# A change to a kernel

A Trainium2 kernel in raw Bass. Each change is traced through the code before it is run; then its result is given, and at the end why.

## The inputs

From the reference program:

~~~python
D_MODEL = 2048
BATCH = 1
SEQ = 1024
DEPTH = 1
DEC_BATCH = 8
DEC_SEQ = 1
PAST_LEN = 256
PAGE_SIZE = 128
SSM_WIDTH = D_MODEL // 2
SSM_GROUP_SIZE = 16
SSM_GROUPS = SSM_WIDTH // SSM_GROUP_SIZE
SSM_STATE = 64
DT_MIN = 1e-3
DT_MAX = 1e-1
SB_HEAD_DIM = 128
SB_WIDTH = D_MODEL // 2
SB_HEADS = SB_WIDTH // SB_HEAD_DIM
SB_SCALE = 1.0 / math.sqrt(SB_HEAD_DIM)
SB_BIAS_LO = -7.0
SB_BIAS_HI = -5.0
Q_BLOCK = 128
RMS_EPS = 1e-6
SPLITS = (SSM_WIDTH, 2 * SSM_WIDTH, 2 * SSM_WIDTH + SB_WIDTH, 2 * SSM_WIDTH + 2 * SB_WIDTH,
          2 * SSM_WIDTH + 3 * SB_WIDTH, 2 * SSM_WIDTH + 4 * SB_WIDTH,
          2 * SSM_WIDTH + 4 * SB_WIDTH + D_MODEL)
N_IN = 2 * SSM_WIDTH + 4 * SB_WIDTH + 2 * D_MODEL
kernel_name = 'hybrid_s5_stickbreaking_gated_step'
~~~

The reference program's inputs, by name, type and shape:

~~~text
x_prompt: float32 [1, 1024, 2048]
x_sample: float32 [8, 1, 2048]
cache_k: float32 [1, 20, 128, 8, 128]
cache_v: float32 [1, 20, 128, 8, 128]
state_ssm_re: float32 [1, 8, 64, 64]
state_ssm_im: float32 [1, 8, 64, 64]
page_table: int32 [8, 2]
norm_g: float32 [1, 2048]
w_in: float32 [1, 2048, 10240]
ssm_A_re: float32 [1, 64, 64]
ssm_A_im: float32 [1, 64, 64]
ssm_log_dt: float32 [1, 64]
ssm_B_re: float32 [1, 64, 64, 16]
ssm_B_im: float32 [1, 64, 64, 16]
ssm_C_re: float32 [1, 64, 16, 64]
ssm_C_im: float32 [1, 64, 16, 64]
ssm_D: float32 [1, 1024]
glu_w: float32 [1, 1024, 1024]
glu_b: float32 [1, 1024]
sb_bias: float32 [1, 8]
w_branch_a: float32 [1, 1024, 2048]
w_branch_b: float32 [1, 1024, 2048]
w_out: float32 [1, 2048, 2048]
norm_f: float32 [2048]
~~~

## The kernel

This version passes the check below. Parts that the changes do not touch are left out, as marked.

~~~python
import math
import numpy as np
import concourse.bass as bass
from concourse import mybir
F32 = mybir.dt.float32
F32R = mybir.dt.float32r
I32 = mybir.dt.int32
ALU = mybir.AluOpType
ACT = mybir.ActivationFunctionType
AX = mybir.AxisListType
P = 128
D_MODEL, SEQ, NEW = 2048, 1024, 8
TOK = SEQ + NEW
WIDTH = D_MODEL // 2
HEADS, HEAD = 8, 128
GROUPS, GC, STATE = 64, 16, 64
N_PAGES, PAGE = 2, 128
KT = D_MODEL // P
CK = 8
FT = WIDTH // P
NB = 3
NC = TOK // NB
CH = 8
NCH = SEQ // CH
HG = 4
EPS = 1e-6
# ... lines 27 to 33 stand in the diff
DVE_A = 176
PRIMED = 1
TILES = 10
CHUNKS = 2 * TILES
PTS = 8 * TILES
U, Q, K, V, ZB, ZA, GB0, GB1, GA0, GA1 = range(TILES)
def weight_column(tile, i):
    at = {U: 0, ZA: 1, Q: 2, K: 3, V: 4, ZB: 5}
    if tile in at:
        return at[tile] * WIDTH + i * P
    base = 6 * WIDTH + (D_MODEL if tile in (GB0, GB1) else 0)
    return base + i * 2 * P + (P if tile in (GA1, GB1) else 0)
class Carve:
    def __init__(self, buf):
        self.buf, self.at = buf, 0
    def take(self, cols, parts=P):
        a = self.buf[0:parts, self.at:self.at + cols]
        self.at += cols
        assert self.at <= WORK, self.at
        return a
class Chain:
    def __init__(self, eng, sem, base=0):
        self.eng, self.sem, self.base, self.n = eng, sem, base, 0
    def __call__(self, *instructions):
        for ins in instructions:
            self.n += 1
            ins.then_inc(self.sem, 1)
        self.eng.wait_ge(self.sem, self.base + self.n)
def build(stack, nc, x_prompt, x_sample, cache_k, cache_v, st_re, st_im, page_table, norm_g, w_in, A_re, A_im, log_dt,
          B_re, B_im, C_re, C_im, Dw, glu_w, glu_b, sb_bias, w_a, w_b, w_out, norm_f,
          y_prompt, y_sample, k_prompt, v_prompt, k_sample, v_sample, re_prompt, im_prompt, re_sample, im_sample):
    def sb(name, shape, dt=F32):
        return nc.alloc_sbuf_tensor(name, shape, dt)
    def sem(name):
        return nc.alloc_semaphore(name)
    def dram(name, shape):
        return nc.dram_tensor(name, shape, F32, kind="Internal").ap()
    x_at = (nc.sbuf_base + 31) // 32 * 32
    XH = sb("x_high", [P, KT, TOK], F32R)
    xl_at = (nc.sbuf_base + 31) // 32 * 32
    XL = sb("x_low", [P, KT, TOK], F32R)
    raw = [sb(f"w_raw{b}", [P, CK, P]) for b in range(2)]
    hi = [sb("w_high0", [P, CK, P], F32R)]
    hi1_at = (nc.sbuf_base + 31) // 32 * 32
    hi.append(sb("w_high1", [P, CK, P], F32R))
# ... lines 79 to 84 left out
    work = sb("work", [P, WORK])
    ident = sb("ident", [P, P])
# ... lines 87 to 103 left out
    B0 = sb("first_inputs", [P, P])[:, :]
    pages = sb("pages", [1, NEW * N_PAGES], I32)
    acc = [nc.alloc_psum_tensor(f"acc{s}", [P, NB, 512], F32) for s in range(2)]
    side = nc.alloc_psum_tensor("side", [P, 2, 512], F32)
# ... lines 108 to 147 left out
    M1 = m_flat[:, 0:512].rearrange("p (g q) -> p g q", g=HG)
    M2 = m_flat[:, 512:1024].rearrange("p (g q) -> p g q", g=HG)
    Kt = m_flat[0:GC, 0:HG * 15 * GC].rearrange("p (g q) -> p g q", g=HG)
    T1, T2 = m_flat[:, 0:512], m_flat[:, 512:1024]
    N1 = c.take(HG * 9 * GC).rearrange("p (g q) -> p g q", g=HG)
    N2 = c.take(HG * 9 * GC).rearrange("p (g q) -> p g q", g=HG)
# ... lines 154 to 164 left out
    Bc, Bm = c.take(HG * GC), c.take(HG * GC)
# ... lines 166 to 172 left out
    B0T = c.take(P)
# ... lines 174 to 189 left out
    gb = [c.take(TOK) for _ in range(2)]
    Zs = c.take(2 * 64)
    rows_o = stage[0][0:NEW, 0:WIDTH]
    one_hot = stage[1][:, 2 * P:4 * P]
    select = nc.alloc_sbuf_tensor_at("row_select", [P, 2 * P], F32R, offset=stage_at + TOK * 4)
    ozs = c.take(HEADS * NEW)
    ysum = gb[0]
    c = Carve(work)
    kv = [c.take(2 * WIDTH) for _ in range(2)]
    qbc = [c.take(WIDTH) for _ in range(2)]
    sz = [c.take(TOK) for _ in range(2)]
    ga = sz
    SLOT, USE = (0, 1, 2, 3, 0, 1, 2, 0), (1, 1, 1, 1, 2, 2, 2, 3)
    SLOT_AT = (0, 2 * WIDTH, 4 * WIDTH, FT * TOK)
    values = [work[:, a:a + 2 * WIDTH] for a in SLOT_AT]
    split_v = nc.alloc_sbuf_tensor_at("values_split", [P, FT * TOK + 2 * WIDTH], F32R, offset=work_at)
    values_lo = [split_v[:, a:a + WIDTH] for a in SLOT_AT]
    values_hi = [split_v[:, a + WIDTH:a + 2 * WIDTH] for a in SLOT_AT]
    c = Carve(gb[1])
    s_z, s_l, s_r = c.take(256, 64), c.take(256, 64), c.take(256, 64)
    c = Carve(work)
    h = c.take(B1 * D_MODEL).rearrange("p (b n) -> p b n", b=B1)
    h2 = over_xh[:, :, EARLY:EARLY + B2 * P].rearrange("p f (b n) -> p f b n", b=B2)
    h8 = over_xl[0:NEW, :, EARLY + P:EARLY + 2 * P]
    nf, junk = over_xl[:, :, EARLY:EARLY + P], over_xl[:, :, EARLY + P:EARLY + 2 * P]
    fresh = EARLY + B2 * P
    split_xl = nc.alloc_sbuf_tensor_at("split_over_x_low", [P, KT, TOK], F32R, offset=xl_at)
    raw4 = [r[:, :, :] for r in raw] + [over_xh[:, CK * n:CK * n + CK, fresh:fresh + P] for n in range(2)]
    hi4 = [b[:, :, :] for b in hi] + [split_xl[:, CK * n:CK * n + CK, fresh:fresh + P] for n in range(2)]
    lo4 = [b[:, :, :] for b in lo] + [split_xl[:, CK * n:CK * n + CK, fresh - P:fresh] for n in range(2)]
    hi4f = [b[:, :, :].bitcast(F32) for b in hi] + [b.bitcast(F32) for b in hi4[2:4]]
    raw_loaded = [sem("raw_loaded0"), sem("raw_loaded1")]
    hi_ready, lo_ready, chunk_used = sem("hi_ready"), sem("lo_ready"), sem("chunk_used")
    stage_ready = [sem("stage_ready0"), sem("stage_ready1")]
    stage_sent = [sem("stage_sent0"), sem("stage_sent1")]
    den_ready, consts_in = sem("den_ready"), sem("consts_in")
    act_chain, pool_consts, br_a, br_b, h_rstd = [sem(s) for s in
        ("act_chain", "pool_consts", "branch_a_used", "branch_b_used", "h_rstd")]
    g_in_rows, xs_in = sem("norm_g_rows_in"), sem("x_new_in")
    pre_mm, xs_sq, xs_hi = sem("prologue_mm"), sem("x_new_squares"), sem("x_new_high")
    gcol_ready = sem("norm_g_col_ready")
    squared, var_ready, std_ready, x_scaled_v, x_tr, x_hi, x_lo = [sem(s) for s in
        ("squares", "variance", "std", "x_scaled_v", "x_transposed", "x_hi", "x_lo")]
    dve_chain, pool_chain = sem("dve_chain"), sem("pool_chain")
    dt_in, par_in, par_mm = sem("log_dt_in"), sem("param_in"), sem("param_transposed")
# ... lines 235 to 240 stand in the diff
        ("s5_u_sent", "s5_ug_in", "s5_yj_sent", "s5_yj_in", "s5_pq_mm", "s5_v_ready", "s5_y_mm",
         "s5_yj_ready", "s5_fin_ready", "s5_p_copied", "s5_scanned", "s5_swapped_in")]
    hn_ready, ys_mm, ys_ready, yt_mm, yt_ready, y_sent, st_sent = [sem(s) for s in
        ("s5_hn_ready", "s5_ys_mm", "s5_ys_ready", "s5_yt_mm", "s5_yt_ready", "s5_y_sent", "s5_state_sent")]
    at_in, v_tr, vtok_ready, k_tr, ktok_ready, new_tr, new_ready, kv_sent = [sem(s) for s in
        ("attn_in", "v_tr", "vtok_ready", "k_tr", "ktok_ready", "new_tr", "new_ready", "kv_sent")]
    sc_mm, z_ready, lr_ready, l_ready, arg_ready, w_ready, w_tr, wt_ready, pv_mm, oz_ready, oz_sent, szb_ready = [sem(s) for s in
        ("score_mm", "z_ready", "lr_ready", "log_ready", "arg_ready", "w_ready", "w_tr", "wt_ready", "pv_mm", "oz_ready",
         "oz_sent", "szb_ready")]
    xa_ready, xb_ready = sem("act_hi_ready"), sem("act_lo_ready")
    tile_in = [sem(f"tile_in{t}") for t in range(FT)]
    y_gelu = sem("y_gelu")
    sz_in, y2_ready = [sem("sz_in0"), sem("sz_in1")], sem("y2_ready")
    pg_in, pg_k, pg_v, q_in = sem("pages_in"), [sem("page_k0"), sem("page_k1")], [sem("page_v0"), sem("page_v1")], [sem("q_in0"), sem("q_in1")]
    zs_part, zs_tr, sarg_ready, sl_ready, sw_ready, sw_tr, swt_ready, spv_mm, ozs_ready = [sem(s) for s in
        ("zs_part", "zs_tr", "sarg_ready", "slog_ready", "sw_ready", "sw_tr", "swt_ready",
         "spv_mm", "ozs_ready")]
    g_in = [sem("gates_in0"), sem("gates_in1")]
    m_in_s = [sem("products_in0"), sem("products_in1")]
    ga_sent = [sem("products_sent0"), sem("products_sent1")]
    o_used = sem("o_slots_used")
    nf_in, h_norm, y_out, new_res = [sem(s) for s in ("norm_f_in", "h_norm", "y_out", "new_residual")]
    x_res = [sem(f"x_res{q}") for q in range(4)]
    raw_more = [sem("raw_loaded2"), sem("raw_loaded3")]
    h_final, h_last = sem("rows_final_dve"), sem("rows_final_act")
    o_ready, o_tr, o_added = [[sem(f"{n}{s}") for s in range(2)] for n in ("out_evacuated", "out_transposed", "out_added")]
    osm_tr = sem("out_new_tr")
    glu_n, br_n = sem("glu_gate"), sem("merged_ready")
    v_weighed, v_sum, v_hi, v_lo = sem("values_weighed"), sem("values_summed"), sem("values_high"), sem("values_low")
    pg_v2, pg_v3 = sem("page_v2"), sem("page_v3")
    GLU0 = FT * CHUNKS
    BR0 = GLU0 + FT
    BRB = BR0 + KT
    OUT0 = BR0 + 2 * KT
    HI_M = 3 * FT + 1
    STORE = (12, 14, 16, 18, 20)
    block = stack.enter_context(nc.Block())
    rawf = [r[:, :, :] for r in raw]
    xres_v = x_prompt[0]
    def f32(ap):
        return ap.bitcast(F32)
    def chunk_of(cn, last):
        if cn < CHUNKS - 4 or not last:
            return cn // 2, cn % 2
        return ((GA0, 0), (GA1, 0), (GA0, 1), (GA1, 1))[cn - (CHUNKS - 4)]
# ... lines 286 to 294 left out
    def _(sp):
# ... lines 296 to 344 left out
        def phase_a(i, last):
# ... lines 346 to 384 left out
            def s5_seeds(hf):
                g0 = i * (2 * HG) + hf * HG
                for dst, src in ((N1, t_n[0]), (N2, t_n[1])):
                    sp.dma_start(dst[:, :, 0:GC], src[:, bass.ds(g0 * GC, HG * GC)].rearrange("p (g c) -> p g c", g=HG)).then_inc(n_in, 16)
            def u_groups():
# ... lines 390 to 393 left out
                rows = t_u.rearrange("(g c) (t j) -> t c g j", c=GC, t=CH)
                for tau in range(CH):
                    sp.dma_start(Ug[tau * GC:(tau + 1) * GC], rows[CH - 1 - tau][:, :, 0:NCH]).then_inc(ug_in, 16)
                us_rows = t_us.rearrange("(f g c) b -> g c f b", f=2, g=HG)
                for g in range(HG):
                    sp.dma_start(us_diag[g * 2 * GC:g * 2 * GC + GC, :, g * NEW:(g + 1) * NEW], us_rows[g]).then_inc(ug_in, 16)
            def y_rows(hf):
                sp.wait_ge(yj_ready, i * 2 + hf + 1)
                rows = t_yj.rearrange("(g c) (t j) -> t c g j", c=GC, t=CH)
                for t in range(CH):
                    sp.dma_start(rows[t][:, hf * HG:(hf + 1) * HG],
                                 xy[t * GC:(t + 1) * GC, hf * 512:(hf + 1) * 512].rearrange("p (g j) -> p g j", g=HG)).then_inc(yj_sent, 16)
# ... lines 406 to 408 left out
            def toeplitz(hf):
                sp.wait_ge(kt_ready, i * 2 + hf + 1)
                sp.wait_ge(kt_pad, i * 2 + hf + 1)
                for tau in range(CH):
                    sp.dma_start(Toep[tau * GC:(tau + 1) * GC], Kt[:, :, tau * GC:(tau + CH) * GC]).then_inc(toep_in, 16)
# ... lines 414 to 686 left out
    def _(act):
# ... lines 688 to 705 left out
        nc.scalar.copy(gcol[:, :], side[:, 1, 0:KT]).then_inc(gcol_ready, 1)
# ... lines 707 to 715 left out
        nc.scalar.copy(XH[:, :, SEQ:TOK], snorm.rearrange("p (b f) -> p f b", f=KT)).then_inc(xs_hi, 1)
# ... lines 717 to 729 left out
        nc.scalar.copy(hi[0][:, :, :], raw[0][:, :, :]).then_inc(hi_ready, 1)
# ... lines 731 to 736 left out
        nc.scalar.copy(S_in.rearrange("p (g b) -> p g b", b=NEW), acc[0][:, 0, :].rearrange("p (b g) -> p g b", b=NEW)).then_inc(s_seed_ready, 1)
        for n in range(KT + 3, KT + 5):
            x_high(n)
        nc.scalar.copy(C_in[0:64].rearrange("p (a n) -> p a n", a=2), side[0:64, :, :]).then_inc(seed_ready, 1)
        for n in range(KT + 5, 2 * KT):
            x_high(n)
        def evacuate(i, t, late=False):
            act.wait_ge(chunk_used, i * CHUNKS + (CHUNKS - 1 if late else 2 * (t + 1)) + PRIMED)
            if t == U:
                act.wait_ge(s5_in, i * 192 + 96)
                nc.scalar.copy(uT.rearrange("p (t b j) -> p b j t", t=CH, b=NB), acc_v(0).rearrange("p b (j t) -> p b j t", t=CH))
                nc.scalar.copy(u_new, acc[0][:, NB - 1, NC - NEW:NC]).then_inc(u_ready, 1)
                return
            if t == ZB:
                act.wait_ge(at_in, i * 48 + 48 + PRIMED)
                nc.scalar.activation(tok3(szb), acc_v(t % 2), ACT.Silu)
                nc.scalar.activation(szb_s[:, bass.ds(i, 1), :], acc[t % 2][:, NB - 1:NB, NC - NEW:NC], ACT.Silu).then_inc(szb_ready, 1)
                return
            s, m = stage_of(t)
            if t == GB0:
                act.wait_ge(at_in, i * 48 + 48 + PRIMED)
            else:
                act.wait_ge(stage_sent[s], i * (48, 64)[s] + (32 if t == GA0 else 16 * m) + PRIMED)
            if t in (Q, K, V):
                nc.scalar.copy(tok3(stage[s][:, :]), acc_v(t % 2)).then_inc(stage_ready[s], 1)
            else:
                nc.scalar.activation(tok3(stage[s][:, :]), acc_v(t % 2), ACT.Silu if t == ZA else ACT.Sigmoid).then_inc(stage_ready[s], 1)
        def split_hi(b, loaded, used):
            act.wait_ge(raw_loaded[b], loaded)
            act.wait_ge(chunk_used, used + PRIMED)
            nc.scalar.copy(hi[b][:, :, :], raw[b][:, :, :]).then_inc(hi_ready, 1)
        def y_high(t):
            act.wait_ge(tile_in[t], 32)
            nc.scalar.copy(XH[:, t, :], f32(XL[:, t, :])).then_inc(xa_ready, 1)
        def phase_a(i, last):
            for p in range(PTS):
                if p % 4 == 0:
                    cn = p // 4 + 1
                    split_hi(cn % 2, i * (CHUNKS * 8) + 16 * (cn // 2) + 16, i * CHUNKS + cn - 1)
                if p % 8 == 0 and 0 < p < 72 and p // 8 - 1 != ZB:
                    evacuate(i, p // 8 - 1)
                if p == (76 if last else 72):
                    evacuate(i, GA0, last)
                if last:
                    for t in range(1, FT):
                        if p == Y_AT[t]:
                            y_high(t)
                if p == ZB_AT:
                    evacuate(i, ZB)
# ... lines 786 to 796 stand in the diff
                        nc.scalar.copy(fo, side[0:HG, 1, 0:P]).then_inc(fin_ready, 1)
                        nc.scalar.copy(xy[:, hf * 512:(hf + 1) * 512], side[:, 0, :]).then_inc(yj_ready, 1)
                    if p == YS[hf]:
                        act.wait_ge(ys_mm, 2 * i + hf + 1)
                        if hf == 1:
                            act.wait_ge(st_sent, i * 320 + 160 + PRIMED)
                        nc.scalar.copy(ysT[:, hf * 64:(hf + 1) * 64], side[0:NEW, 1, 0:64])
                        nc.scalar.copy(SO, side[0:HG * NEW, 0, 0:P]).then_inc(ys_ready, 1)
                if p == YT + 1:
                    act.wait_ge(yt_ready, 2 * i + 2)
                    nc.scalar.activation(xy, xy, ACT.Gelu).then_inc(y_gelu, 1)
                if p == VT:
                    act.wait_ge(v_tr, i + 1)
                    nc.scalar.copy(vtok, side_flat).then_inc(vtok_ready, 1)
                if p == NTR:
                    act.wait_ge(new_tr, i + 1)
                    nc.scalar.copy(smp, side[0:NEW, 0, 0:3 * P]).then_inc(new_ready, 1)
                for qb in range(8):
                    w = P * (qb + 1)
                    if p == EXP[qb]:
                        act.wait_ge(arg_ready, 8 * i + qb + 1 + PRIMED)
                        nc.scalar.activation(zb[qb % 2][:, 0:w], zb[qb % 2][:, 0:w], ACT.Exp).then_inc(w_ready, 1)
                    if p == WT[qb]:
                        act.wait_ge(w_tr, 8 * i + qb + 1)
                        nc.scalar.copy(wT[:, 0:w], side_flat[:, 0:w]).then_inc(wt_ready, 1)
                if last and p == EXP[6]:
                    y_high(0)
                for qb in range(8):
                    w = P * (qb + 1)
                    if p == SC[qb]:
                        act.wait_ge(lr_ready, 8 * i + qb + 1)
                        nc.scalar.activation(lk[:, 0:w], lk[:, 0:w], ACT.Exp).then_inc(act_chain, 1)
                        act.wait_ge(act_chain, 8 * i + qb + 1)
                        nc.scalar.activation(lk[:, 0:w], lk[:, 0:w], ACT.Ln, bias=1.0).then_inc(l_ready, 1)
            evacuate(i, GA1)
        with act.Fori(0, FT - 1) as i:
            phase_a(i, False)
        phase_a(FT - 1, True)
        for f in range(FT):
            split_hi((f + 1) % 2, 16 * ((GLU0 + f + 1) // 2 + 1), GLU0 + f)
            act.wait_ge(chunk_used, GLU0 + f + 1 + PRIMED)
            if f < 2:
                act.wait_ge(stage_sent[f], FT * (48, 64)[f] + PRIMED)
            else:
                act.wait_ge(xb_ready, FT + f - 1)
            nc.scalar.activation(tok3(stage[f % 2][:, :]), acc_v(f % 2), ACT.Sigmoid, bias=glub[:, f:f + 1]).then_inc(glu_n, 1)
            act.wait_ge(y2_ready, f + 1)
            nc.scalar.copy(XH[:, FT + f, :], stage[f % 2][:, :]).then_inc(xa_ready, 1)
        def branch_hi(n):
            split_hi((n + 1) % 2, 16 * ((BR0 + n + 1) // 2 + 1), BR0 + n)
        def o_high(t):
            act.wait_ge(tile_in[t], 48)
            nc.scalar.copy(XH[:, t, 0:SEQ], f32(XL[:, t, 0:SEQ])).then_inc(xa_ready, 1)
        def weigh_second_page(b):
            act.wait_ge((pg_v + [pg_v2, pg_v3])[SLOT[b]], 32 * USE[b])
            for hd in range(HEADS):
                page = values[SLOT[b]][:, WIDTH + hd * HEAD:WIDTH + (hd + 1) * HEAD]
                w = 64 + b * HEADS + hd
                last_op = nc.scalar.mul(page, page, Zs[:, w:w + 1])
            last_op.then_inc(v_weighed, 1)
        def values_high(b):
            act.wait_ge(v_sum, b + 1)
            nc.scalar.copy(values_hi[SLOT[b]], values[SLOT[b]][:, 0:WIDTH]).then_inc(v_hi, 1)
        for n in range(KT):
# ... lines 861 to 868 left out
            if n == 11:
                act.wait_ge(sw_tr, 1)
                nc.scalar.copy(Zs, side[:, 0, 0:N_PAGES * 64]).then_inc(swt_ready, 1)
# ... lines 872 to 888 left out
            if n == KT - 1:
                act.wait_ge(spv_mm, NEW)
                nc.scalar.copy(rows_o.rearrange("p (a n) -> p a n", a=2), side[0:NEW, :, :]).then_inc(swt_ready, 1)
                act.wait_ge(ozs_ready, 1)
                nc.scalar.copy(XH[:, 0:HEADS, SEQ:TOK], ozs.rearrange("p (t b) -> p t b", b=NEW)).then_inc(xa_ready, 1)
        def merged_hi(t):
            act.wait_ge(br_n, t + 1)
            if t < FT:
                nc.scalar.copy(XH[:, FT + t, :], stage[t % 2][:, :]).then_inc(xa_ready, 1)
            else:
                if t < KT - 1:
                    act.wait_ge(o_used, t - FT + 1)
                nc.scalar.copy(XH[:, t - FT, :], M[t - FT]).then_inc(xa_ready, 1)
# ... lines 902 to 912 left out
        def last_hi(m):
# ... lines 914 to 918 left out
            nc.scalar.copy(hi4[m % 4], raw4[m % 4]).then_inc(hi_ready, 1)
        def evacuate_out(half, j, s):
            act.wait_ge(chunk_used, j * 4 + (OUT0 + 32 * half + 2 * s + 2) + PRIMED)
            act.wait_ge(o_tr[s], j + 8 * half + PRIMED)
            if half == 0:
                nc.scalar.copy(outs_new[:, bass.ds(j * 2 + s, 1), :], acc[s][:, 1, LATE - NEW:LATE].unsqueeze(1))
                nc.scalar.copy(stage[s][:, 0:2 * LATE].rearrange("p (a n) -> p a n", a=2), acc[s][:, 0:2, 0:LATE]).then_inc(o_ready[s], 1)
            else:
                nc.scalar.copy(stage[s][:, 0:EARLY], acc[s][:, 0, 0:EARLY]).then_inc(o_ready[s], 1)
# ... lines 928 to 969 left out
    def _(pool):
        nc.gpsimd.memset(zero1[:, :], 0.0).then_inc(pool_chain, 1)
        nc.gpsimd.memset(ident[:, :], 0.0).then_inc(pool_chain, 1)
# ... lines 973 to 976 left out
        nc.gpsimd.affine_select(out=ident[:, :], in_=ident[:, :], compare_op=ALU.not_equal, fill=1.0, base=0,
# ... lines 978 to 1044 left out
                step(G.tensor_tensor(rho, sr_, sr_, ALU.mult))
                sc_, ss_, sr_ = er, ei, rho
                if _ < 2:
                    step(G.tensor_copy(T[8], er))
                    step(G.tensor_copy(T[9], ei))
                    step(G.tensor_copy(T[10], rho))
                    sc_, ss_, sr_ = T[8], T[9], T[10]
        pool.wait_ge(den_ready, 1)
        decay()
        pool.wait_ge(den_ready, 2)
        sine_cosine()
        transition()
        input_weight()
        powers()
        step(G.tensor_scalar(ei[64:128], ei[64:128], -1.0, None, ALU.mult))
        table_steps = 3 + step.n
        PER = 2 * POOL_HALF
        with pool.Fori(0, FT) as i:
            for hf in range(2):
                step = Chain(pool, pool_chain, i * PER + (table_steps + hf * POOL_HALF))
                pool.wait_ge(s5_in, i * 192 + 96 * (hf + 1))
                if hf == 0:
                    pool.wait_ge(oz_ready, 8 * i + PRIMED)
                else:
                    pool.wait_ge(y_mm, 2 * i + 1)
                pwv = pw.rearrange("p (a g) -> p a g", a=12)
                step(nc.gpsimd.tensor_copy(pwv[:, 0:7, :], tab[:, :, bass.ds(i * (2 * HG) + hf * HG, HG)]))
                step(nc.gpsimd.tensor_tensor(Bm[64:128, :], zero1[64:128, :].broadcast_to([64, HG * GC]), Bm[64:128, :], ALU.subtract))
                def wide(a, n):
                    return pwv[:, a, :].unsqueeze(2).broadcast_to([P, HG, n])
                def cmul(o1, o2, x1, x2, cr, ci, n, sign, done=None):
                    t = [q[:, 0:HG * n].rearrange("p (g n) -> p g n", g=HG) for q in PT]
                    step(nc.gpsimd.tensor_tensor(t[0], x1, wide(cr, n), ALU.mult),
                         nc.gpsimd.tensor_tensor(t[1], x2, wide(ci, n), ALU.mult),
                         nc.gpsimd.tensor_tensor(t[2], x2, wide(cr, n), ALU.mult),
                         nc.gpsimd.tensor_tensor(t[3], x1, wide(ci, n), ALU.mult))
                    first, second = (ALU.subtract, ALU.add) if sign > 0 else (ALU.add, ALU.subtract)
                    if done is None:
                        step(nc.gpsimd.tensor_tensor(o1, t[0], t[1], first),
                             nc.gpsimd.tensor_tensor(o2, t[2], t[3], second))
                    else:
                        step(nc.gpsimd.tensor_tensor(o1, t[0], t[1], first))
                        nc.gpsimd.tensor_tensor(o2, t[2], t[3], second).then_inc(done, 1)
                        pool.wait_ge(done, 2 * i + hf + 1)
                def square(cr, ci, dr, di):
# ... lines 1090 to 1097 stand in the diff
                cmul(M1[:, :, 0:GC], M2[:, :, 0:GC], BcX, BmX, 2, 3, GC, 1)
                for n, cr, ci in doubled:
                    w = n * GC
                    cmul(M1[:, :, w:2 * w], M2[:, :, w:2 * w], M1[:, :, 0:w], M2[:, :, 0:w], cr, ci, w, 1,
                         m_ready if n == 4 else None)
                    if n == 1:
                        square(0, 1, 4, 5)
                    if n == 2:
                        square(4, 5, 10, 11)
                pool.wait_ge(n_in, i * 64 + 32 * (hf + 1))
                for n, cr, ci in doubled:
                    w = n * GC
                    cmul(N1[:, :, w:2 * w], N2[:, :, w:2 * w], N1[:, :, 0:w], N2[:, :, 0:w], cr, ci, w, -1)
                cmul(N1[:, :, 8 * GC:9 * GC], N2[:, :, 8 * GC:9 * GC], N1[:, :, 4 * GC:5 * GC], N2[:, :, 4 * GC:5 * GC], 10, 11, GC, -1,
                     n_ready)
                if hf == 1:
                    pool.wait_ge(hn_ready, 2 * i + 1)
                tA = [q[:, 0:HG * NEW].rearrange("p (g b) -> p g b", g=HG) for q in PT]
                step(nc.gpsimd.tensor_tensor(tA[0], h12[:, 0], wide(0, NEW), ALU.mult),
                     nc.gpsimd.tensor_tensor(tA[1], h12[:, 1], wide(1, NEW), ALU.mult))
                nc.gpsimd.tensor_tensor(hA, tA[0], tA[1], ALU.subtract).then_inc(ha_ready, 1)
                pool.wait_ge(ha_ready, 2 * i + hf + 1)
                assert step.n == POOL_HALF, step.n
    @block.vector
    def _(dve):
        V = nc.vector
        step = Chain(dve, dve_chain)
        for s in (oz_ready, arg_ready, o_added[0], o_added[1]):
            dve.sem_inc(s, PRIMED)
        def rsqrt(var, std, out, w, ch):
            ch(V.reciprocal(out, std))
            ch(V.tensor_tensor(w, out, out, ALU.mult))
            ch(V.tensor_tensor(w, w, var, ALU.mult))
            ch(V.tensor_scalar(w, w, -0.5, 1.5, ALU.mult, ALU.add))
            ch(V.tensor_tensor(out, out, w, ALU.mult))
        dt = T[2]
        Ar, Ai = T[0], T[1]
        Y, na, ra = T[5], T[25], T[17]
        em1, ex = T[10], T[11]
        hh, q_, sn, cs = T[12:16]
        cm1 = T[16]
        ar, ai, wr, wi, er, ei, rho = T[17:24]
        mr, t0, t1 = T[4:7]
        den, part = T[24], T[26]
        def exp_parts(x, n, r, p, s):
# ... lines 1143 to 1221 left out
            x_low(n)
        for n in range(KT + 3, 2 * KT):
            x_low(n)
        dve.wait_ge(consts_in, 16 * (3 + NEW))
        base = step.n
        def y_low(t):
            dve.wait_ge(xa_ready, t + 1)
            V.tensor_tensor(XL[:, t, :], f32(XL[:, t, :]), f32(XH[:, t, :]), ALU.subtract).then_inc(xb_ready, 1)
        def turning(i, hf, ch, powers):
            if 0 in powers:
                ch(V.tensor_copy(turn[:, 0:3, :], tab[:, 4:7, bass.ds(i * (2 * HG) + hf * HG, HG)]),
                   V.memset(Er[:, :, 0:1], 1.0), V.memset(Ei[:, :, 0:1], 0.0))
            er, ei, sq, both = turn[:, 0, :], turn[:, 1, :], turn[:, 3:5, :], turn[:, 5, :]
            for k in powers:
                w = 1 << k
                cr, ci = [turn[:, a, :].unsqueeze(2).broadcast_to([P, HG, w]) for a in range(2)]
                x1, x2 = Er[:, :, 0:w], Ei[:, :, 0:w]
                t = [q[:, 0:HG * w].rearrange("p (g n) -> p g n", g=HG) for q in TT]
                ch(V.tensor_tensor(t[0], x1, cr, ALU.mult), V.tensor_tensor(t[1], x2, ci, ALU.mult),
                   V.tensor_tensor(t[2], x2, cr, ALU.mult), V.tensor_tensor(t[3], x1, ci, ALU.mult))
                ch(V.tensor_tensor(Er[:, :, w:2 * w], t[0], t[1], ALU.subtract),
                   V.tensor_tensor(Ei[:, :, w:2 * w], t[2], t[3], ALU.add))
                if k < 6:
                    ch(V.tensor_tensor(sq[:, 0, :], er, er, ALU.mult), V.tensor_tensor(sq[:, 1, :], ei, ei, ALU.mult),
                       V.tensor_tensor(both, er, ei, ALU.mult))
                    ch(V.tensor_tensor(er, sq[:, 0, :], sq[:, 1, :], ALU.subtract), V.tensor_tensor(ei, both, both, ALU.add))
        def phase_a(i, last):
            ch = Chain(dve, dve_chain, i * DVE_A + base)
            for p in range(PTS):
                if p % 4 == 0:
                    cn = p // 4 + 1
                    split_lo(cn % 2, i * CHUNKS + cn + 1)
                if last:
                    for t in range(FT):
                        if p == Y_AT[t]:
                            y_low(t)
                for hf in range(2):
                    if p == TURN[hf]:
                        dve.wait_ge(m_ready, 1)
                        dve.wait_ge(s5_in, i * 192 + 96)
                        if hf == 1:
                            dve.wait_ge(y_mm, 2 * i + 1)
                        turning(i, hf, ch, range(5))
                    if p == TURN[hf] + 4:
# ... lines 1266 to 1271 stand in the diff
                        dve.wait_ge(ha_ready, 2 * i + hf + 1)
                        dve.wait_ge(toep_in, (i * 2 + (hf + 1)) * (16 * CH))
                        e_r = Er.rearrange("p g j -> p (g j)")
                        V.tensor_copy(T2, side[:, 0, :]).then_inc(p_copied, 1)
                        ch(V.tensor_tensor(T1, side[:, 0, :], e_r, ALU.mult))
                    if p == SCAN[hf]:
                        dve.wait_ge(swap_in, i * 128 + (64 * hf + 32))
                        ch(V.tensor_tensor(swapped_p, swapped_p, Ei.rearrange("p g j -> p (g j)"), ALU.mult))
                        ch(V.tensor_tensor(T1, T1, swapped_p, ALU.add))
                        for g in range(HG):
                            last_op = V.tensor_tensor_scan(T2[:, g * NCH:(g + 1) * NCH],
                                                        turn[:, 2, g:g + 1].broadcast_to([P, NCH]),
                                                        T1[:, g * NCH:(g + 1) * NCH], 0.0, ALU.mult, ALU.add)
                        last_op.then_inc(t_ready, 1)
                        dve.wait_ge(t_ready, 2 * i + hf + 1)
                        V.memset(V1[:, :, 0:1], 0.0)
                        ch(V.tensor_tensor(V1[:, :, 1:NCH + 1], Er, T2.rearrange("p (g j) -> p g j", g=HG), ALU.mult))
                    if p == ROT[hf]:
                        dve.wait_ge(swap_in, i * 128 + (64 * hf + 64))
                        tsg = swapped_t.rearrange("p (g j) -> p g j", g=HG)
                        ch(V.tensor_tensor(tsg, tsg, Ei, ALU.mult))
                        V.tensor_tensor(V1[:, :, 1:NCH + 1], V1[:, :, 1:NCH + 1], tsg, ALU.subtract).then_inc(v_ready, 1)
                    if p == YM[hf]:
                        dve.wait_ge(fin_ready, 2 * i + hf + 1)
                        V.tensor_tensor(hn, hA, side[:, 1, 256:256 + HG * NEW].rearrange("p (g b) -> p g b", g=HG), ALU.add).then_inc(hn_ready, 1)
                if p == YT:
                    dve.wait_ge(yt_mm, i + 1)
                    V.scalar_tensor_tensor(xy[:, SEQ:TOK], u_off[:, :, NCH], dcol[:, bass.ds(i, 1)], side[:, 0, 0:NEW], ALU.mult, ALU.add).then_inc(yt_ready, 1)
                    dve.wait_ge(yj_in, i * 16 + 16)
                    V.scalar_tensor_tensor(xy[:, 0:SEQ].rearrange("p (j t) -> p t j", t=CH), u_off[:, :, 0:NCH], dcol[:, bass.ds(i, 1)],
                                           y_off, ALU.mult, ALU.add).then_inc(yt_ready, 1)
                if p == KTR:
                    dve.wait_ge(k_tr, i + 1)
                    V.tensor_copy(ktok, side_flat).then_inc(ktok_ready, 1)
                for qb in range(8):
                    if p == PV[qb]:
                        if qb == 0:
                            dve.wait_ge(szb_ready, i + 1)
                        dve.wait_ge(pv_mm, 8 * i + qb + 1)
                        qs = szb[:, qb * P:(qb + 1) * P]
                        V.tensor_tensor(qs, qs, side[:, 0, 0:P], ALU.mult).then_inc(oz_ready, 1)
                for qb in range(8):
                    w = P * (qb + 1)
                    if p == ST[qb]:
# ... lines 1316 to 1369 left out
        for n in range(KT):
# ... lines 1371 to 1398 left out
            if n == KT - 1:
                dve.wait_ge(zs_tr, 2)
                last_op = V.tensor_tensor(ozs.rearrange("p (h b) -> p h b", h=HEADS),
                                          side[:, 0, 0:HEADS * NEW].rearrange("p (h b) -> p h b", h=HEADS), szb_s[:, :, :], ALU.mult)
                last_op.then_inc(ozs_ready, 1)
# ... lines 1404 to 1530 left out
    def _(pe):
        mm, tr = nc.tensor.matmul, nc.tensor.transpose
# ... lines 1533 to 1538 left out
        tr(side[:, 1, 0:KT], grow, ident[0:KT, 0:KT]).then_inc(pre_mm, 1)
        pe.wait_ge(xs_in, 16)
        tr(acc[1][:, 2, 0:P], xs, ident[:, :]).then_inc(pre_mm, 1)
# ... lines 1542 to 1545 left out
        for n in range(2):
            a_, o = A_rows[:, 64 * n:64 * n + 64], P + 64 * n
            one(side[0:64, 1, o:o + 64], a_, ident[0:64, 0:64])
            last = one(side[64:128, 1, o:o + 64], a_, ident[0:64, 0:64])
        last.then_inc(par_mm, 1)
        def x_transposes(n):
# ... lines 1552 to 1555 left out
            for b in range(4):
                if k == 0:
                    pe.wait_ge(x_scaled_v, 4 * half + b + 1)
                last = tr(x_bank(n)[:, b * P:(b + 1) * P], x_block(4 * half + b)[:, k, :], ident[:, :])
            last.then_inc(x_tr, 1)
        ALL = [(a, a * NC, NC) for a in range(NB)]
# ... lines 1562 to 1569 left out
        def first_tile():
# ... lines 1571 to 1574 left out
            for k in range(FT):
                last = tr(side_flat[:, k * P:(k + 1) * P], C_rows[:, k, :], ident[:, :])
            last.then_inc(par_mm, 1)
            for k in range(4):
                last = tr(acc[0][:, 0, k * P:(k + 1) * P], S_rows[:, k, :], ident[:, :])
# ... lines 1580 to 1583 left out
            split_ready(1)
            pe.wait_ge(s_seed_ready, 1)
            for k in range(CK):
                last_op = products(0, k, k, 0, ALL[0:1], k == 0, False)
                x_transposes(KT + 6 + k)
            for n in range(KT + 6 + CK, 2 * KT):
                x_transposes(n)
            pe.wait_ge(x_lo, 2 * KT)
            for k in range(CK):
                last_op = products(0, k, k, 0, ALL[1:], k == 0, False)
            last_op.then_inc(chunk_used, 1)
            split_ready(2)
            for k in range(CK):
                last_op = products(1, k, CK + k, 0, ALL, False, k == CK - 1)
            last_op.then_inc(chunk_used, 1)
        def acc_free(i, t):
            if t in (0, 1):
                pe.wait_ge(stage_ready[t], i * 4 + PRIMED)
                if t == 1:
                    pe.wait_ge(seed_ready, 2)
            elif t - 2 == U:
                pe.wait_ge(u_ready, i + 1)
            elif t - 2 == ZB:
                pe.wait_ge(szb_ready, i + 1)
            else:
                s, m = stage_of(t - 2)
                pe.wait_ge(stage_ready[s], i * 4 + m + 1 + PRIMED)
        def phase_a(i, last, steps):
            for p in steps:
                cn = p // 4
                t, half = chunk_of(cn, last)
                if p % 4 == 0:
                    if half == 0:
                        acc_free(i, t)
                    split_ready(i * CHUNKS + cn + 1)
                for kk in (2 * (p % 4), 2 * (p % 4) + 1):
                    k = half * CK + kk
                    last_op = products(cn % 2, kk, k, t % 2, ALL, k == 0, k == KT - 1)
                if p % 4 == 3:
                    last_op.then_inc(chunk_used, 1)
                for hf in range(2):
                    if p == BT[hf]:
                        pe.wait_ge(m_ready, 2 * i + hf + 1)
                        if hf == 0:
                            pe.wait_ge(oz_ready, 8 * i + PRIMED)
# ... lines 1629 to 1642 stand in the diff
                            pe.wait_ge(ug_in, i * 192 + 192)
                        for g in range(HG):
                            last_op = one(side[:, 0, g * P:(g + 1) * P], B1T[:, g, :], Ug[:, HG * hf + g, :])
# ... lines 1646 to 1651 stand in the diff
                            mm(out, Toep[:, g, :], Ug[:, HG * hf + g, :], start=True, stop=False)
                            mm(out, N1[:, g, GC:9 * GC], V1[:, g, 0:NCH], start=False, stop=True)
                        tr(side[0:HG, 1, 0:P], V1[:, :, NCH], ident[:, :])
                        one(side[:, 1, 256:256 + HG * NEW], B0T, us_diag[:, hf, :]).then_inc(y_mm, 1)
                    if p == YS[hf]:
                        pe.wait_ge(hn_ready, 2 * i + hf + 1)
                        pe.wait_ge(yj_ready, 2 * i + hf + 1)
                        for g in range(HG):
                            one(side[0:NEW, 1, g * GC:(g + 1) * GC], hn[:, g, :], N1[:, g, 0:GC])
                        tr(side[0:HG * NEW, 0, 0:P], hn_flat, ident[:, :]).then_inc(ys_mm, 1)
                if p == YN:
                    pe.wait_ge(ys_ready, 2 * i + 2)
                    one(side[:, 0, 0:NEW], ysT, ident[0:NEW, 0:NEW]).then_inc(yt_mm, 1)
                if p == VT:
                    pe.wait_ge(at_in, i * 48 + 48 + PRIMED)
                    pe.wait_ge(yt_ready, 2 * i + 2)
                    for kb in range(8):
                        last_op = tr(side_flat[:, kb * P:(kb + 1) * P], vT[:, kb * P:(kb + 1) * P], ident[:, :])
                    last_op.then_inc(v_tr, 1)
                if p == KTR:
                    pe.wait_ge(z_ready, 8 * i + 4)
                    for kb in range(8):
                        last_op = tr(side_flat[:, kb * P:(kb + 1) * P], kT[:, kb * P:(kb + 1) * P], ident[:, :])
                    last_op.then_inc(k_tr, 1)
                if p == NTR:
                    pe.wait_ge(vtok_ready, i + 1)
                    for n, src in enumerate((qT, kT, vT)):
                        last_op = tr(side[0:NEW, 0, n * P:(n + 1) * P], src[:, SEQ:TOK], ident[:, :])
                    last_op.then_inc(new_tr, 1)
                for qb in range(8):
                    if p == WT[qb]:
                        pe.wait_ge(w_ready, 8 * i + qb + 1)
                        if qb == 2:
                            pe.wait_ge(ktok_ready, i + 1)
                        elif qb < 7:
                            pe.wait_ge(z_ready, 8 * i + qb + 2)
                        else:
                            pe.wait_ge(oz_ready, 8 * i + 7 + PRIMED)
                        for kb in range(qb + 1):
                            last_op = tr(side_flat[:, kb * P:(kb + 1) * P], zb[qb % 2][:, kb * P:(kb + 1) * P], ident[:, :])
                        last_op.then_inc(w_tr, 1)
                    if p == PV[qb]:
                        pe.wait_ge(wt_ready, 8 * i + qb + 1)
                        for kb in range(qb + 1):
                            last_op = mm(side[:, 0, 0:P], vtok[:, kb * P:(kb + 1) * P], wT[:, kb * P:(kb + 1) * P], start=kb == 0, stop=kb == qb)
                        last_op.then_inc(pv_mm, 1)
                for qb in range(8):
                    w = P * (qb + 1)
                    if p == SC[qb]:
# ... lines 1701 to 1706 left out
                        for a in range(0, w, 512):
                            e = min(a + 512, w)
                            last_op = one(side_flat[:, a:e], qT[:, qb * P:(qb + 1) * P], kT[:, a:e])
                        last_op.then_inc(sc_mm, 1)
# ... lines 1711 to 1725 left out
        def decode_scores():
            pe.wait_ge(zs_part, NEW)
            for n in range(N_PAGES):
                last = tr(side[0:64, 0, n * P:(n + 1) * P], Zs[:, n * 64:(n + 1) * 64], ident[:, :])
            last.then_inc(zs_tr, 1)
        def decode_weights():
            pe.wait_ge(sw_ready, 1)
            for n in range(N_PAGES):
                last = tr(side[:, 0, n * 64:(n + 1) * 64], s_z[:, n * P:(n + 1) * P], ident[0:64, 0:64])
# ... lines 1735 to 1743 left out
        def decode_rows():
            pe.wait_ge(swt_ready, 2)
            for hd in range(HEADS):
                last = tr(side[:, 0, hd * NEW:(hd + 1) * NEW], rows_o[:, hd * HEAD:(hd + 1) * HEAD], ident[0:NEW, 0:NEW])
# ... lines 1748 to 1793 left out
        def turn(half, j, s):
            pe.wait_ge(o_ready[s], j + (8 * half + 1) + PRIMED)
            pe.wait_ge(o_added[s], j + 8 * half + PRIMED)
            for blk in range(B2 if half else 4):
                last = tr(side[:, s, blk * P:(blk + 1) * P], stage[s][:, blk * P:(blk + 1) * P], ident[:, :])
            if half == 0:
                last = tr(acc[s][:, 2, 0:P], stage[s][:, 4 * P:5 * P], ident[:, :])
# ... lines 1801 to 1831 left out
        for f in range(KT):
            last = tr(acc[f // 8][0:NEW, 1 + f // 4 % 2, f % 4 * P:(f % 4 + 1) * P], outs_new[:, f, :], ident[:, :])
# ... lines 1834 to 1859 left out
~~~

## The check

Each version is built for the chip and then run in the instruction-level simulator with its race detector on. The run must end, and the outputs must be finite and agree with the reference within bounds. A version can fail by a data race, a semaphore race, a deadlock, NaN or inf, wrong values, a read of memory that it has not written, or a refusal by the build. The simulator fills memory that was never written with NaN and refuses most reads of bytes that still belong to an earlier tile.

## Change 1, to the kernel above

~~~diff
--- before.py
+++ after.py
@@ -27,7 +27,7 @@
 SCALE = 1.0 / math.sqrt(HEAD)
 NEG = -1e30
 WORK = 10656
-POOL_HALF = 62
+POOL_HALF = 60
 B1, B2 = 5, 3
 EARLY = B2 * P
 LATE = (TOK - EARLY) // 2
@@ -235,6 +235,7 @@
     u_ready = sem("u_ready")
     s5_in, seed_in, seed_ready, s_seed_ready, seed_out, m_ready, n_ready, n_in, ha_ready = [sem(s) for s in
         ("s5_in", "seed_in", "seed_ready", "state_seed_ready", "seed_out", "s5_m_ready", "s5_n_ready", "s5_n_in", "s5_ha_ready")]
+    b0_ready, b0_mm, b0t_ready = sem("s5_b0_ready"), sem("s5_b0_mm"), sem("s5_b0t_ready")
     b_mm, bt_ready, k_mm, kt_ready, kt_pad, toep_in = [sem(s) for s in
         ("s5_b_mm", "s5_bt_ready", "s5_k_mm", "s5_kt_ready", "s5_kt_pad", "s5_toep_in")]
     u_sent, ug_in, yj_sent, yj_in, pq_mm, v_ready, y_mm, yj_ready, fin_ready, p_copied, t_ready, swap_in = [sem(s) for s in
@@ -786,11 +787,14 @@
                 for hf in range(2):
                     if p == BT[hf]:
                         act.wait_ge(b_mm, 2 * i + hf + 1)
-                        nc.scalar.copy(B0T, side[:, 1, 0:P])
                         nc.scalar.copy(B1T, side[:, 0, :].rearrange("p (g s) -> p g s", g=HG)).then_inc(bt_ready, 1)
+                        nc.scalar.copy(B0.rearrange("p (g c) -> p g c", g=HG), M1[:, :, 0:2 * GC]).then_inc(b0_ready, 1)
                     if p == KM[hf]:
                         act.wait_ge(k_mm, 2 * i + hf + 1)
+                        act.wait_ge(b0_ready, 2 * i + hf + 1)
                         nc.scalar.copy(Kt[:, :, 7 * GC:15 * GC], side[0:GC, 0, :].rearrange("p (g q) -> p g q", g=HG)).then_inc(kt_ready, 1)
+                        act.wait_ge(b0_mm, 2 * i + hf + 1)
+                        nc.scalar.copy(B0T, side[:, 1, 0:P]).then_inc(b0t_ready, 1)
                     if p == YM[hf]:
                         act.wait_ge(y_mm, 2 * i + hf + 1)
                         act.wait_ge(st_sent, i * 320 + 160 * hf + PRIMED)
@@ -1090,8 +1094,7 @@
                     a, b = pwv[:, cr, :], pwv[:, ci, :]
                     step(nc.gpsimd.tensor_tensor(pwv[:, 7, :], a, a, ALU.mult),
                          nc.gpsimd.tensor_tensor(pwv[:, 8, :], b, b, ALU.mult),
-                         nc.gpsimd.tensor_tensor(pwv[:, 9, :], a, b, ALU.mult),
-                         nc.gpsimd.tensor_copy(B0.rearrange("p (g c) -> p g c", g=HG), M1[:, :, 0:2 * GC]))
+                         nc.gpsimd.tensor_tensor(pwv[:, 9, :], a, b, ALU.mult))
                     step(nc.gpsimd.tensor_tensor(pwv[:, dr, :], pwv[:, 7, :], pwv[:, 8, :], ALU.subtract),
                          nc.gpsimd.tensor_tensor(pwv[:, di, :], pwv[:, 9, :], pwv[:, 9, :], ALU.add))
                 doubled = ((1, 0, 1), (2, 4, 5), (4, 10, 11))
@@ -1266,6 +1269,7 @@
                         turning(i, hf, ch, range(5, 7))
                     if p == KM[hf]:
                         dve.wait_ge(k_mm, 2 * i + hf + 1)
+                        dve.wait_ge(b0_ready, 2 * i + hf + 1)
                         V.memset(Kt[:, :, 0:7 * GC], 0.0).then_inc(kt_pad, 1)
                     if p == PQ[hf]:
                         dve.wait_ge(pq_mm, 2 * i + hf + 1)
@@ -1629,14 +1633,16 @@
                         else:
                             pe.wait_ge(ys_ready, 2 * i + 1)
                         for g in range(HG):
-                            tr(side[:, 0, g * P:(g + 1) * P], M1[:, g, :], ident[:, :])
-                        tr(side[:, 1, 0:P], B0, ident[:, :]).then_inc(b_mm, 1)
+                            last_op = tr(side[:, 0, g * P:(g + 1) * P], M1[:, g, :], ident[:, :])
+                        last_op.then_inc(b_mm, 1)
                     if p == KM[hf]:
                         pe.wait_ge(n_ready, 2 * i + hf + 1)
                         pe.wait_ge(bt_ready, 2 * i + hf + 1)
                         for g in range(HG):
                             last_op = one(side[:, 0, g * P:(g + 1) * P], M1[:, g, :], N1[:, g, 0:CH * GC])
                         last_op.then_inc(k_mm, 1)
+                        pe.wait_ge(b0_ready, 2 * i + hf + 1)
+                        tr(side[:, 1, 0:P], B0, ident[:, :]).then_inc(b0_mm, 1)
                     if p == PQ[hf]:
                         pe.wait_ge(kt_ready, 2 * i + hf + 1)
                         if hf == 0:
@@ -1646,6 +1652,7 @@
                         last_op.then_inc(pq_mm, 1)
                     if p == YM[hf]:
                         pe.wait_ge(v_ready, 2 * i + hf + 1)
+                        pe.wait_ge(b0t_ready, 2 * i + hf + 1)
                         pe.wait_ge(toep_in, (i * 2 + (hf + 1)) * (16 * CH))
                         for g in range(HG):
                             out = side[:, 0, g * P:(g + 1) * P]
~~~

### Trace

1. Hunks in order.
- `POOL_HALF` goes from 62 to 60.
- Semaphores `b0_ready`, `b0_mm` and `b0t_ready` are new.
- ACT at BT drops the B0T copy from `side[:, 1, 0:P]` and, after the B1T copy, copies `M1[:, :, 0:2 * GC]` to B0.
- ACT at KM waits `b0_ready`, copies Kt, waits `b0_mm`, then copies B0T.
- Pool's `square` loses its B0 copy.
- DVE at KM waits `b0_ready` before the Kt memset.
- PE at BT puts `b_mm` on the last M1 transpose. At KM it gains a `b0_ready` wait and the B0 transpose into side bank 1. At YM it gains a wait on `b0t_ready`.

2. Does the Pool count still close? The assertion is `assert step.n == POOL_HALF`. Per half:
- tab copy 1, Bm subtract 1: 2.
- First M cmul: 6, giving 8.
- Doublings n=1 and n=2: 6 each, giving 20. Doubling n=4 has `done`, so 5 counted: 25.
- Two squares, formerly 4+2 each: 12, giving 37.
- N doublings: 18, giving 55. Last N cmul with `done`: 5, giving 60.
- tA: 2, giving 62.

The old constant matches. Each square is now 3+2, so the total is 60. `PER = 2 * POOL_HALF` becomes 120 and the bases i*120 + table_steps + hf*60 follow. For i=0, 3 and 7 the second half starts 60 above the first, which is what 60 chained increments give. The count closes.

3. Does B0 receive the same data? Pool copied M1 columns 0:32 of each group after doubling n=1 had written columns 16:32. Later doublings write 32:64 and 64:128, never 0:32. ACT reads after `act.wait_ge(b_mm, 2 * i + hf + 1)`. PE increments `b_mm` after `pe.wait_ge(m_ready, 2 * i + hf + 1)`, and `m_ready` sits on the n=4 doubling, past the waited n=1 steps. Shapes are [128, 4, 32] on both sides and B0 is [128, 128] fp32. ScalarE may read and write SBUF, so the operands are legal.

`m_ready` is on the o2 instruction, which is M2. The o1 write to M1 is waited by `step` before that, so its completion is covered too.

4. Can M1 be overwritten while ACT is still copying it? `Kt = m_flat[0:GC, 0:HG * 15 * GC]` covers columns 0:960 on partitions 0:16, so it overlaps M1. Within the S5 steps there are three groups of writers.
- ACT's Kt copy: it is behind `act.wait_ge(b0_ready, 2 * i + hf + 1)`, a real completion wait on the same engine.
- DVE's memset of Kt: it is behind `dve.wait_ge(b0_ready, 2 * i + hf + 1)`. T1 and T2 are written later, at PQ, by the same engine.
- Pool's next M1 write: for hf=1 it follows `y_mm` 2i+1, and PE waited on `b0_ready` at KM before it. For hf=0 of the next trip it follows `oz_ready` 8i+PRIMED, which DVE raises after its own `b0_ready` waits.

For i=0, hf=0 the value is 1; for hf=1 it is 2; for i=7, hf=1 it is 16. One ACT instruction per half raises it. These close.

5. Can B0 be rewritten while PE transposes it? The transpose of half h raises `b0_mm`, and ACT waits for that count at KM of half h before it reaches BT of half h+1. So the read is complete before the next write.

The first write lands on the storage named `first_inputs`. No prologue use of it is printed. What is printed is that `first_tile` waits `x_lo` at 2*KT on PE, and PE's matmuls complete in program order according to the Trainium skill's TensorE page. ACT's first B0 write waits `b_mm`=1, issued after all that. So PE readers and DVE work leading to `x_lo` are behind it. No printed reader remains open.

6. Does the B0 transpose meet another user in side bank 1? Its old place was BT, behind `oz_ready` 8i+PRIMED for hf=0 and `ys_ready` 2i+1 for hf=1. The new place comes after the same waits in PE order.

For hf=1, bank 1 holds first-half results: ACT reads fo and xy, DVE reads columns 256 and up for `hn`, ACT reads ysT. DVE's read ends at `hn_ready`, for which PE waits at YS. ACT's reads end before `ys_ready`. All are behind PE at BT[1].

For the first half, the previous tile's last attention products end at `oz_ready`, past `wt_ready`.

7. Does anything enter bank 1 between KM and ACT's copy at KM? PE's next step at PQ writes `side[:, 0, ...]` only, after `kt_ready`. ACT may read bank 1 while PE writes bank 0. The PSUM page states the collision per bank and quadrant, so different banks are safe. DVE at PQ reads bank 0 as well.

The next bank 1 writes are at YM: the V1 transpose to `side[0:HG, 1, 0:P]` and the us_diag product. Both follow `pe.wait_ge(b0t_ready, 2 * i + hf + 1)`, so ACT's read has ended.

Could attention transposes or scores fall between? VT waits `yt_ready` 2i+2, after both YM slots. The slot constants and the waits at SC are left out, so their positions cannot be listed. The printed S5 chain already holds bank 0 through this stretch, and scores and transposes start in bank 0. No bank-1-only user is printed there.

At KM itself, the k_mm products go to bank 0 while the transpose goes to bank 1. ACT reads Kt from bank 0 after `k_mm`, concurrently with a bank 1 write. No collision. A start flag on the transpose clears bits only in bank 1, where no accumulation group is open.

8. Is B0T itself ordered? PE reads it at YM as the stationary operand, under `b0t_ready`. The next ACT write is at the next half's KM, after ACT waited `y_mm` for the previous half at YM. That orders write after read. Its live interval starts later than before and ends at the same YM, so no carve neighbour is newly exposed.

9. Is the shortened meaning of `b_mm` safe? It is now on the last M1 transpose to bank 0, and ACT reads only bank 0 for B1T at BT. `bt_ready` now covers just B1T, which PE needs at PQ, and the freeing of bank 0 for KM. Bank 1 no longer depends on it.

10. Can the waits form a cycle? The order is PE `b_mm`, ACT `bt_ready` and `b0_ready`, PE `k_mm` then `b0_mm`, ACT `kt_ready` then `b0t_ready`, PE at PQ and then at YM. ACT waits `b0_mm` at KM. PE's way there needs `n_ready` from Pool plus `bt_ready` and `b0_ready`, both already issued by ACT. Pool before `n_ready` waits `n_in` and nothing from KM. DVE's new wait needs only ACT at BT. No cycle appears for i=0, a middle trip or i=7.

11. Semaphores and space: three semaphores are added to roughly 150 printed, below the 256 on the core, of which some are reserved. No SBUF or PSUM is allocated. Each new semaphore has one incrementing engine and one increment per half, so counts 1 to 16 match every wait.

12. The riskiest new access is ACT's late read of M1, since Kt is written over the same bytes. The `b0_ready` waits on ACT and DVE at KM close it. The second is bank 1 held until YM, closed by `b0t_ready`. The remaining uncertainty is the left-out slot constants and any prologue users of B0. The forecast is that the version passes.

Verdict before the run: it passes the check (chance of passing: 90 in 100).

### Result

The version passed the check. It also gave the right result on a Trainium2 chip.

## Why change 1 passed

A near version failed with a data race:

~~~text
RaceCondition: Single-core race (core 0)
WRITE(work) without proper synchronization with prior op READ(work) which is Activation instruction #60, but this WRITE is only synchronized with Activation instructions through #59.
Prior Instruction I-1835 : ACT TensorCopy out=[dt.float32@first_inputs_set:[[128, 128], [1, 128]]] in=[dt.float32@work_set+3088:[[10656, 128], [128, 4], [1, 32]]]  update:S[s5_b0_ready]++1
Current Instruction I-3821 : DVE Memset wait:S[s5_k_mm]>=R[DVE_tmp_3818] out=[dt.float32@work_set+3088:[[10656, 16], [240, 4], [1, 112]]] mode=Const constant=0  update:S[s5_kt_pad]++1
~~~

From that version to this one:

~~~diff
--- before.py
+++ after.py
@@ -1270,4 +1270,5 @@
                     if p == KM[hf]:
                         dve.wait_ge(k_mm, 2 * i + hf + 1)
+                        dve.wait_ge(b0_ready, 2 * i + hf + 1)
                         V.memset(Kt[:, :, 0:7 * GC], 0.0).then_inc(kt_pad, 1)
                     if p == PQ[hf]:
~~~

The change could most easily break where Kt is written over M1. `Kt = m_flat[0:GC, 0:HG * 15 * GC]` shares bytes with `M1[:, :, 0:2 * GC]`, which ACT now copies to B0 after it raises `bt_ready`. PE's `k_mm` waits for `n_ready` and `bt_ready`, so it covers the B1T copy but not the B0 copy behind it.

DVE's memset of `Kt[:, :, 0:7 * GC]` writes columns 0:112 and 240:352 of the first two groups on 16 partitions. The B0 copy reads columns 0:32 and 256:288, which lie inside them. The line `dve.wait_ge(b0_ready, 2 * i + hf + 1)` orders the pair.

The near version lacks only that wait. Its message names the pair: ACT I-1835, Activation instruction #60, reads work and updates `s5_b0_ready`; DVE Memset I-3821 waits only on `s5_k_mm` and is synchronized through #59. That #59 is the B1T copy is inferred from the printed order. The rule comes from the message and the code: a wait covers only what its increment follows.

Before the change Pool made the copy inside `square`, whose `step` completed before `m_ready`, so `k_mm` already covered it. ACT's own Kt copy has the matching `b0_ready` wait.

The trace in hindsight. The forecast was right. Step 4 decided it: it names the Kt overlap and the `b0_ready` waits on ACT and DVE.

Step 6 is false in "bank 1 holds first-half results: ACT reads fo and xy": xy is read from `side[:, 0, :]`, bank 0; fo is in bank 1.

Step 10 is false in "nothing from KM": for hf=1 Pool waits `y_mm` 2i+1, which PE raises after KM of the first half. That is an earlier half, so no cycle follows.

The counts recount: 62 becomes 60, and each new semaphore reaches 16. Steps 5 and 7 rested partly on left-out prologue lines and slot constants; the pass settles those doubts for the checker, and the chip gave the right result.

To carry over. When a copy moves to another engine behind an already raised semaphore, check every later writer of its source, aliased names included, for a wait that covers the copy itself and not only the instruction before it.
